# A change to a kernel

A Trainium2 kernel in Tile. Each change is traced through the code before it is run; then its result is given, and at the end why.

## The inputs

From the reference program:

~~~python
D_MODEL = 1024
BATCH = 1
SEQ = 512
DEPTH = 1
N_META = 16
GRID_W = 64
Q_BLOCK = 128
EPS = 1e-6
A_HEADS = 8
A_HEAD_DIM = 64
A_QK_WIDTH = A_HEADS * 2 * A_HEAD_DIM
A_V_WIDTH = A_HEADS * 2 * A_HEAD_DIM
B_HEADS = 8
B_KV_HEADS = 2
B_GROUP = B_HEADS // B_KV_HEADS
B_HEAD_DIM = 128
B_Q_WIDTH = B_HEADS * B_HEAD_DIM
B_KV_WIDTH = B_KV_HEADS * B_HEAD_DIM
ROPE_THETA = 10000.0
SPLITS = (A_QK_WIDTH, A_QK_WIDTH, A_V_WIDTH, B_Q_WIDTH, B_KV_WIDTH, B_KV_WIDTH, D_MODEL, D_MODEL)
IN_WIDTH = sum(SPLITS)
N_EXPERTS = 16
EXPERT_FF = 512
CAPACITY_FACTOR = 2
kernel_name = 'hybrid_diffattn_axialgqa_ecmoe_encoder'
_drawn_inputs = setup_inputs
def setup_inputs(seed: int = 0) -> dict:
    key = jax.random.key(seed)
    ks = jax.random.split(key, 24)
    f32 = jnp.float32
    def nrm(k, shape, scale):
        return jax.random.normal(k, shape, f32) * scale
    def gain(k, shape):
        return 1.0 + 0.02 * jax.random.normal(k, shape, f32)
    return {
        'x': nrm(ks[0], (BATCH, SEQ, D_MODEL), 1.0),
        'meta_tokens': nrm(ks[1], (N_META, D_MODEL), 1.0),
        'g_mix': gain(ks[2], (DEPTH, D_MODEL)),
        'w_in': nrm(ks[3], (DEPTH, D_MODEL, IN_WIDTH), D_MODEL ** -0.5),
        'lambda_q1': nrm(ks[4], (DEPTH, A_HEAD_DIM), 0.1),
        'lambda_k1': nrm(ks[5], (DEPTH, A_HEAD_DIM), 0.1),
        'lambda_q2': nrm(ks[6], (DEPTH, A_HEAD_DIM), 0.1),
        'lambda_k2': nrm(ks[7], (DEPTH, A_HEAD_DIM), 0.1),
        'g_subln': gain(ks[8], (DEPTH, 2 * A_HEAD_DIM)),
        'g_qnorm': gain(ks[9], (DEPTH, B_HEAD_DIM)),
        'g_knorm': gain(ks[10], (DEPTH, B_HEAD_DIM)),
        'w_branch_a': nrm(ks[11], (DEPTH, A_V_WIDTH, D_MODEL), A_V_WIDTH ** -0.5),
        'w_branch_b': nrm(ks[12], (DEPTH, B_Q_WIDTH, D_MODEL), B_Q_WIDTH ** -0.5),
        'w_out': nrm(ks[13], (DEPTH, D_MODEL, D_MODEL), D_MODEL ** -0.5),
        'g_ffn': gain(ks[14], (DEPTH, D_MODEL)),
        'w_router': nrm(ks[15], (DEPTH, D_MODEL, N_EXPERTS), D_MODEL ** -0.5),
        'w_gate': nrm(ks[16], (DEPTH, N_EXPERTS, D_MODEL, EXPERT_FF), D_MODEL ** -0.5),
        'w_up': nrm(ks[17], (DEPTH, N_EXPERTS, D_MODEL, EXPERT_FF), D_MODEL ** -0.5),
        'w_down': nrm(ks[18], (DEPTH, N_EXPERTS, EXPERT_FF, D_MODEL), EXPERT_FF ** -0.5),
        'g_final': gain(ks[19], (D_MODEL,)),
    }
def setup_inputs(seed=0):
    import zlib
    import numpy as np
    out = dict(_drawn_inputs(seed))
    spreads = {}
    factors = {'g_mix': 3.076,
     'lambda_k1': 3.209,
     'lambda_q2': 3.39,
     'g_subln': 4.672,
     'g_qnorm': 8.0,
     'g_knorm': 8.0,
     'g_ffn': 4.249,
     'g_final': 2.842}
    for name, (base, spread) in spreads.items():
        noise = np.random.default_rng([zlib.crc32(name.encode()), seed]).standard_normal(out[name].shape)
        drawn = base * np.exp(spread * noise) if base else spread * noise
        out[name] = __import__('jax').numpy.asarray(drawn.astype(out[name].dtype))
    for name, factor in factors.items():
        out[name] = (out[name] * factor).astype(out[name].dtype)
    return out
~~~

## The kernel

This version passes the check below.

~~~python
import math
from contextlib import ExitStack
import numpy as np
import concourse.bass as bass
import concourse.tile as tile
from concourse import mybir
from concourse._compat import with_exitstack
F32 = mybir.dt.float32
F32R = mybir.dt.float32r
U32 = mybir.dt.uint32
I32 = mybir.dt.int32
AF = mybir.ActivationFunctionType
OP = mybir.AluOpType
AX = mybir.AxisListType
PSUM = bass.MemoryType.PSUM
DRAM = bass.MemoryType.DRAM
P = 128
D = 1024
S = 512
M = 16
L = S + M
HL = L // 2
NC = D // P
NH = 8
EPS = 1e-6
GRID_W = 64
THETA = 10000.0
NE = 16
FF = 512
CAP = 2 * L // NE
LAM_INIT = 0.8 - 0.6 * math.exp(-0.0)
QT = [(128 * i, 128) for i in range(4)] + [(S, M)]
C_QA, C_KA, C_VA, C_QB, C_KB, C_VB, C_GA, C_GB = 0, 1024, 2048, 3072, 4096, 4352, 4608, 5632
def MANUAL(tc):
    return tc.manual_schedule()
def shape_constants():
    pos = np.concatenate([np.arange(M, L), np.arange(M)])
    dist = np.abs(pos[:S, None] - pos[None, :]).astype(np.float32)
    dist[:, S:] = 0.0
    bias = -4.0 * dist
    n = np.arange(S)
    row = np.concatenate([n // GRID_W, np.zeros(M)]).astype(np.float32)
    col = np.concatenate([n % GRID_W, np.zeros(M)]).astype(np.float32)
    half = 64
    inv = np.float32(THETA) ** (-np.arange(0, half, 2, dtype=np.float32) / np.float32(half))
    inv = inv.astype(np.float32)
    ar = (row[None, :] * inv[:, None]).astype(np.float32)
    ac = (col[None, :] * inv[:, None]).astype(np.float32)
    cr, sr, cc, sc = np.cos(ar), np.sin(ar), np.cos(ac), np.sin(ac)
    cosT = np.concatenate([cr, cr, cc, cc]).astype(np.float32)
    sinT = np.concatenate([-sr, sr, -sc, sc]).astype(np.float32)
    ident = np.eye(P, dtype=np.float32)
    return {"c_bias": bias, "c_cos": cosT, "c_sin": sinT, "c_ident": ident}
@with_exitstack
def block_kernel(ctx: ExitStack, tc: tile.TileContext, x, meta_tokens, g_mix, w_in,
                 lambda_q1, lambda_k1, lambda_q2, lambda_k2, g_subln, g_qnorm, g_knorm,
                 w_branch_a, w_branch_b, w_out, g_ffn, w_router, w_gate, w_up, w_down,
                 g_final, c_bias, c_cos, c_sin, c_ident, out):
    nc = tc.nc
    w_in = w_in[0]
    wa, wb, wo = w_branch_a[0], w_branch_b[0], w_out[0]
    w_router, w_gate, w_up, w_down = w_router[0], w_gate[0], w_up[0], w_down[0]
    xr = x[0]
    ctx.enter_context(MANUAL(tc))
    def bcast(ap, n):
        return bass.AP(tensor=ap.tensor, offset=ap.offset, ap=[[0, P], [1, n]])
    def column(ap, n):
        return bass.AP(tensor=ap.tensor, offset=ap.offset, ap=[[1, n], [1, 1]])
    const = ctx.enter_context(tc.tile_pool(name="const", bufs=1))
    dram = ctx.enter_context(tc.tile_pool(name="dram", bufs=1, space=DRAM))
    keep = ctx.enter_context(tc.tile_pool(name="keep", bufs=1))
    wk = ctx.enter_context(tc.tile_pool(name="wk", bufs=1))
    psum = ctx.enter_context(tc.tile_pool(name="psum", bufs=1, space=PSUM))
    acc = dram.tile([L, D], F32, name="acc")
    urow = dram.tile([L, D], F32, name="urow")
    xT = dram.tile([NC, P, L], F32, name="xT")
    ident = const.tile([P, P], F32, name="ident")
    ones = const.tile([P, 2], F32R, name="ones")
    onef = const.tile([P, 2], F32, name="onef")
    gcol = const.tile([P, 3], F32, name="gcol")
    gsub, gq, gk = gcol[:, 0:1], gcol[:, 1:2], gcol[:, 2:3]
    zero = const.tile([P, 1], F32, name="zero")
    nlam = const.tile([P, 1], F32, name="nlam")
    idxu = const.tile([CAP, NE], U32, name="idxu")
    affc = const.tile([CAP, NE], F32, name="affc")
    rows = [const.tile([2, 5 * P], F32, name=f"rows{i}") for i in range(2)]
    def pz(w=HL):
        return psum.tile([P, 512], F32, tag="z", bufs=2, name="pz")
    def psc():
        return psum.tile([P, 2, 512], F32, tag="s", bufs=2, name="psc")
    def ptr():
        return psum.tile([P, 512], F32, tag="t", bufs=2, name="ptr")
    clk = [0.0]
    tasks = []
    class Task:
        def __init__(self, gen, delay=0.0, holds=()):
            self.gen, self.ready, self.holds = gen, clk[0] + delay, set(holds)
            tasks.append(self)
        def step(self):
            try:
                delay, freed = next(self.gen)
                self.ready = clk[0] + delay
                self.holds -= set(freed)
                return True
            except StopIteration:
                tasks.remove(self)
                return False
    def tick():
        for t in list(tasks):
            if t in tasks and t.ready <= clk[0]:
                t.step()
    def flush(name):
        while True:
            held = [t for t in tasks if name in t.holds]
            if not held:
                return
            held[0].step()
    def ftile(tag, name, bufs=1, dt=F32, m=P, own=None):
        while True:
            held = [t for t in tasks if tag in t.holds and own not in t.holds]
            if len(held) < bufs:
                break
            held[0].step()
        return wk.tile([m, L], dt, tag=tag, bufs=bufs, name=name)
    def mm(out, lhsT, rhs, start, stop, **kw):
        nc.tensor.matmul(out, lhsT=lhsT, rhs=rhs, start=start, stop=stop, **kw)
        n = 1
        for d in rhs.shape[1:]:
            n *= d
        clk[0] += max(107.0, n / 2.4 + 2.5)
    def tr(out, in_):
        m = in_.shape[0]
        nc.tensor.transpose(out, in_, ident[:m, :m])
        clk[0] += m / 1.2
    def halves(ap):
        return ap.rearrange("p (a b) -> p a b", a=2)
    def chunks(ap, c=4):
        return ap.rearrange("p (c q) -> p c q", c=c)
    def half(hf):
        return slice(hf * HL, (hf + 1) * HL)
    def hi_lo(hi, lo, src):
        nc.scalar.copy(hi, src)
        nc.vector.tensor_sub(lo, src, hi.bitcast(F32))
    def rsqrt(y, a, t):
        nc.vector.tensor_scalar(y.bitcast(I32), a.bitcast(I32), -0.5, 1597463007.0, op0=OP.mult, op1=OP.add)
        nc.vector.tensor_scalar(a, a, -0.5, None, op0=OP.mult)
        for _ in range(3):
            nc.vector.tensor_mul(t, y, y)
            nc.vector.tensor_mul(t, t, a)
            nc.vector.scalar_tensor_tensor(y, t, 1.5, y, op0=OP.add, op1=OP.mult)
    def rstd_col(ss, m, n):
        c = wk.tile([P, 3], F32, tag="rs", bufs=2, name="rs")
        a, y, t = c[:m, 0:1], c[:m, 1:2], c[:m, 2:3]
        nc.vector.tensor_scalar(a, ss, 1.0 / n, EPS, op0=OP.mult, op1=OP.add)
        rsqrt(y, a, t)
        return y
    def drain(gen):
        for _ in gen:
            pass
    nc.sync.dma_start(ident, c_ident)
    u_h = keep.tile([P, NC, L], F32R, tag="u_h", name="u_h")
    u_l = keep.tile([P, NC, L], F32R, tag="u_l", name="u_l")
    stream = []
    loaded, split = {}, {}
    def load_weights(j):
        if j < len(stream) and j not in loaded:
            w, c0 = stream[j]
            raw = wk.tile([P, NC, P], F32, tag="wraw", bufs=3, name="wraw")
            nc.sync.dma_start(raw, w[:, c0:c0 + P].rearrange("(c p) f -> p c f", p=P))
            loaded[j] = raw
    def split_weights(j):
        if j < len(stream) and j not in split:
            load_weights(j)
            wh = wk.tile([P, NC, P], F32R, tag="wh", bufs=2, name="wh")
            wl = wk.tile([P, NC, P], F32R, tag="wl", bufs=2, name="wl")
            hi_lo(wh, wl, loaded[j])
            split[j] = wh, wl
            load_weights(j + 3)
    def project(j, sh, sl, evac, step=4):
        split_weights(j)
        wh, wl = split.pop(j)
        split[j] = None
        for hf in range(2):
            cs = half(hf)
            ps = pz()
            seq = [(a[:, c, :], b[:, c, cs]) for c in range(NC) for a, b in ((wh, sh), (wh, sl), (wl, sh))]
            for i, (a, b) in enumerate(seq):
                mm(ps[:, :HL], a, b, i == 0, i == len(seq) - 1)
                if i % step == step - 1 and i + 1 < len(seq):
                    yield
                if hf == 0 and i == len(seq) // 2:
                    split_weights(j + 1)
            evac(hf, cs, ps[:, :HL])
            yield
    order = []
    for h in range(NH):
        order += [("qa", w_in, C_QA + h * P), ("ka", w_in, C_KA + h * P), ("va", w_in, C_VA + h * P)]
    order += [("kb", w_in, C_KB), ("vb", w_in, C_VB), ("kb", w_in, C_KB + P), ("qb", w_in, C_QB)]
    for h in range(NH):
        if h + 1 < NH:
            order.append(("qb", w_in, C_QB + (h + 1) * P))
        if h == 0:
            order.append(("vb", w_in, C_VB + P))
        order += [("ga", w_in, C_GA + h * P), ("ya", wa, h * P)]
    for d in range(NC):
        if d == 0:
            order += [("gb", w_in, C_GB), ("gb", w_in, C_GB + P)]
        elif d > 1:
            order.append(("gb", w_in, C_GB + d * P))
        order.append(("yb", wb, d * P))
    for d in range(NC):
        order.append(("wo", wo, d * P))
    stream += [(w, c) for _, w, c in order]
    jof = {}
    seen = {}
    for j, (n, _, _) in enumerate(order):
        jof[n, seen.get(n, 0)] = j
        seen[n] = seen.get(n, 0) + 1
    sub = ExitStack()
    first = sub.enter_context(tc.tile_pool(name="first", bufs=2))
    gm = first.tile([P, D], F32, name="gm", bufs=1)
    nc.gpsimd.dma_start(gm, bcast(g_mix, D))
    hts = []
    for i, (q0, m) in enumerate(QT):
        ht = first.tile([P, D], F32, tag="ht", bufs=5, name="ht")
        nc.sync.dma_start(ht[:m], xr[q0:q0 + m, :] if q0 < S else meta_tokens)
        hts.append(ht)
    for j in range(3):
        load_weights(j)
    for i, (q0, m) in enumerate(QT):
        ht = hts[i]
        junk = first.tile([P, D], F32, tag="junk", name="junk")
        ss = first.tile([P, 1], F32, tag="ss", name="ss")
        nc.scalar.activation(junk[:m], ht[:m], AF.Square, accum_out=ss[:m])
        y = rstd_col(ss[:m], m, D)
        hn = first.tile([P, D], F32, tag="hn", name="hn")
        nc.vector.scalar_tensor_tensor(hn[:m], ht[:m], y, gm[:m], op0=OP.mult, op1=OP.mult)
        xt = first.tile([P, NC, P], F32, tag="xt", name="xt")
        for b in range(2):
            pt = ptr()
            for c in range(4):
                nc.tensor.transpose(pt[:, c * m:(c + 1) * m],
                                    ht[:m, (4 * b + c) * P:(4 * b + c + 1) * P], ident[:m, :m])
            nc.scalar.copy(xt[:, 4 * b:4 * b + 4, :m], chunks(pt[:, :4 * m]))
        nc.gpsimd.dma_start(xT[:, :, q0:q0 + m].rearrange("c p q -> p c q"), xt[:, :, :m])
        for b in range(2):
            pt = ptr()
            for c in range(4):
                nc.tensor.transpose(pt[:, c * m:(c + 1) * m],
                                    hn[:m, (4 * b + c) * P:(4 * b + c + 1) * P], ident[:m, :m])
            hi_lo(u_h[:, 4 * b:4 * b + 4, q0:q0 + m], u_l[:, 4 * b:4 * b + 4, q0:q0 + m], chunks(pt[:, :4 * m]))
    nc.vector.memset(onef, 1.0 / P)
    nc.vector.tensor_copy(ones, onef)
    nc.vector.memset(zero, 0.0)
    for r in rows:
        nc.vector.memset(r, 1.0)
    nc.gpsimd.dma_start(gsub, column(g_subln, P))
    nc.gpsimd.dma_start(gq, column(g_qnorm, P))
    nc.gpsimd.dma_start(gk, column(g_knorm, P))
    nc.vector.tensor_scalar(gsub, gsub, 1.0 - LAM_INIT, None, op0=OP.mult)
    lamv = first.tile([P, 4, 64], F32, name="lamv")
    for i, lv in enumerate((lambda_q1, lambda_k1, lambda_q2, lambda_k2)):
        nc.gpsimd.dma_start(lamv[:, i, :], bcast(lv, 64))
    lamp = first.tile([P, 2, 64], F32, name="lamp")
    lams = const.tile([P, 2], F32, name="lams")
    for i in range(2):
        nc.vector.tensor_mul(lamp[:, i, :], lamv[:, 2 * i, :], lamv[:, 2 * i + 1, :])
    nc.vector.reduce_sum(lams, lamp, axis=AX.X)
    nc.scalar.activation(lams, lams, AF.Exp)
    nc.vector.tensor_sub(nlam, lams[:, 1:2], lams[:, 0:1])
    nc.vector.tensor_scalar(nlam, nlam, -LAM_INIT, None, op0=OP.add)
    sub.close()
    biases = keep.tile([P, 2, 4, L], F32, tag="m1", name="biases")
    kbuf = keep.tile([P, 2, 2, L], F32R, tag="obf", name="kbuf")
    nc.gpsimd.dma_start(biases[:, 0], c_bias.rearrange("(i p) k -> p i k", p=P))
    oah = keep.tile([P, NH, L], F32R, tag="o_h", name="oah")
    oal = keep.tile([P, NH, L], F32R, tag="o_l", name="oal")
    st_b = ExitStack()
    at = st_b.enter_context(tc.tile_pool(name="at", bufs=1))
    pb = st_b.enter_context(tc.tile_pool(name="pb", bufs=1))
    cosT = pb.tile([P, L], F32, name="cosT")
    sinT = pb.tile([P, L], F32, name="sinT")
    nc.gpsimd.dma_start(cosT, c_cos)
    nc.gpsimd.dma_start(sinT, c_sin)
    def split_pair(tag, bufs=2):
        h = at.tile([P, L], F32R, tag=tag + "h", bufs=bufs, name=tag + "h")
        l = at.tile([P, L], F32R, tag=tag + "l", bufs=bufs, name=tag + "l")
        return h, l
    def proj_split(j, h, l):
        yield from project(j, u_h, u_l, lambda hf, cs, ps: hi_lo(h[:, cs], l[:, cs], ps))
    def values(j, v, name):
        box = {}
        def evac(hf, cs, ps):
            if hf == 0:
                box["z"] = ftile("f0", "zv", 2)
            nc.scalar.copy(box["z"][:, cs], ps)
        yield from project(j, u_h, u_l, evac)
        z = box["z"]
        vh, vl = v
        def turn():
            pt = ptr()
            for c in range(4):
                tr(pt[:, c * P:(c + 1) * P], z[:, c * P:(c + 1) * P])
            hi_lo(vh[:, :4, :], vl[:, :4, :], chunks(pt))
            yield 0, ()
            pt = ptr()
            tr(pt[:M, :P], z[:, S:])
            hi_lo(vh[:M, 4, :], vl[:M, 4, :], pt[:M, :P])
        Task(turn(), 700, ["f0", name])
    def v_tiles():
        return (at.tile([P, 5, P], F32R, tag="vh", bufs=2, name="vh"),
                at.tile([P, 5, P], F32R, tag="vl", bufs=2, name="vl"))
    def wt_tiles():
        return (at.tile([P, 4, L], F32R, tag="wth", name="wth"), at.tile([P, 4, L], F32R, tag="wtl", name="wtl"),
                at.tile([M, L], F32R, tag="wmh", name="wmh"), at.tile([M, L], F32R, tag="wml", name="wml"))
    def put_wt(wt, w, q0, m):
        th, tl, mh, ml = wt
        pt = ptr()
        for c in range(4):
            tr(pt[:, c * m:(c + 1) * m], w[:m, c * P:(c + 1) * P])
        pm = ptr()
        tr(pm[:M, :m], w[:m, S:])
        hi_lo(th[:, :, q0:q0 + m], tl[:, :, q0:q0 + m], chunks(pt[:, :4 * m]))
        hi_lo(mh[:, q0:q0 + m], ml[:, q0:q0 + m], pm[:M, :m])
    def apply_v(v, wt, hf):
        vh, vl = v
        th, tl, mh, ml = wt
        cs = half(hf)
        ps = pz()
        seq = [(a, b) for c in range(4) for a, b in (
            (vh[:, c, :], th[:, c, cs]), (vh[:, c, :], tl[:, c, cs]), (vl[:, c, :], th[:, c, cs]))]
        seq += [(vh[:M, 4, :], mh[:, cs]), (vh[:M, 4, :], ml[:, cs]), (vl[:M, 4, :], mh[:, cs])]
        for i, (a, b) in enumerate(seq):
            mm(ps[:, :HL], a, b, i == 0, i == len(seq) - 1)
        return ps[:, :HL]
    nrow = [0]
    def add_norm(sq, done, spread=None, holds=()):
        sh = ftile("sqh", "sqh", 1, F32R)
        sl = ftile("sql", "sql", 1, F32R)
        hi_lo(sh, sl, sq)
        Task(norm(sh, sl, done, spread), 2200, {"sqh", "sql", *holds})
    def norm(sh, sl, done, spread):
        row = rows[nrow[0] % 2]
        nrow[0] += 1
        for hf in range(2):
            cs = half(hf)
            ps = pz()
            mm(ps[:2, :HL], ones, sh[:, cs], True, False)
            mm(ps[:2, :HL], ones, sl[:, cs], False, True)
            nc.scalar.copy(row[:, cs], ps[:2, :HL])
        yield 1200, ("sqh", "sql")
        pt = ptr()
        for t in range(5):
            tr(pt[:, 2 * t:2 * t + 2], row[:, t * P:(t + 1) * P])
        c = wk.tile([P, 4, 5], F32, tag="nr", bufs=2, name="nr")
        a, y, t_ = c[:, 0, :], c[:, 1, :], c[:, 2, :]
        nc.vector.tensor_scalar(a, pt[:, :10].rearrange("p (t w) -> p t w", w=2)[:, :, 0], EPS, None, op0=OP.add)
        rsqrt(y, a, t_)
        if spread is None:
            done(c)
            return
        yield 2600, ()
        for hf in range(2):
            ps = pz()
            for k in range(4 * hf, 4 + hf):
                q0, m = QT[k]
                tr(ps[:, q0 % S:q0 % S + m], y[:m, k:k + 1].to_broadcast([m, P]))
            spread(hf, (slice(0, S), slice(S, L))[hf], ps[:, :(S, M)[hf]])
        done()
    def weigh(h, i, wt, combine, prev, after, tags=()):
        yield 0, ()
        w = combine()
        yield 1300, ()
        flush(prev)
        put_wt(wt, w, *QT[i])
        if after is not None:
            Task(after(), 1800, ["av", f"av{h}", *tags])
    def head_a(h, q, k, v, bias):
        qh, ql = q
        kh, kl = k
        wt = wt_tiles()
        flush(f"v{h}")
        def finish():
            o = ftile("f2", "oa", own=f"av{h}")
            sq = ftile("f3", "sqa", own=f"av{h}")
            for hf in range(2):
                ps = apply_v(v, wt, hf)
                nc.scalar.copy(o[:, half(hf)], ps)
                nc.scalar.activation(sq[:, half(hf)], ps, AF.Square)
                if hf == 0:
                    yield 0, ()
            def spread(hf, cs, rb):
                nc.vector.scalar_tensor_tensor(o[:, cs], o[:, cs], gsub, rb, op0=OP.mult, op1=OP.mult)
            add_norm(sq, lambda: hi_lo(oah[:, h, :], oal[:, h, :], o), spread, ["f2", "oa"])
        for i, (q0, m) in enumerate(QT):
            pss = [psc(), psc()]
            for hf in range(2):
                cs = half(hf)
                for n, (a, b) in enumerate(((qh, kh), (qh, kl), (ql, kh))):
                    for mp in range(2):
                        rs = slice(64 * mp, 64 * mp + 64)
                        mm(pss[mp][:m, hf, :HL], a[rs, q0:q0 + m], b[rs, cs], n == 0, n == 2)
            ls = at.tile([P, 4], F32, tag="ls", bufs=3, name="ls")
            pp = []
            for mp in range(2):
                sn = at.tile([P, L], F32, tag="sn", bufs=4, name="sn")
                nm = at.tile([P, 1], F32, tag="nm", bufs=4, name="nm")
                if i < 4:
                    bi = halves(bias[:, i, :])
                else:
                    bi = bass.AP(tensor=zero.tensor, offset=zero.offset,
                                 ap=[list(zero.ap[0]), [0, 2], [0, HL]])[:m]
                nc.vector.tensor_tensor_reduce(halves(sn[:m]), pss[mp][:m, :, :HL], bi, -0.125, 1e30,
                                               op0=OP.add, op1=OP.min, accum_out=nm[:m])
                nc.scalar.activation(sn[:m], sn[:m], AF.Exp, bias=nm[:m], scale=-1.0, accum_out=ls[:m, mp:mp + 1])
                pp.append(sn)
            def combine(ls=ls, pp=pp, m=m):
                nc.vector.reciprocal(ls[:m, 2:4], ls[:m, 0:2])
                nc.vector.tensor_scalar(pp[1][:m], pp[1][:m], ls[:m, 3:4], nlam[:m], op0=OP.mult, op1=OP.mult)
                nc.vector.scalar_tensor_tensor(pp[0][:m], pp[0][:m], ls[:m, 2:3], pp[1][:m],
                                               op0=OP.mult, op1=OP.add)
                return pp[0]
            hold = f"w{h}_{i}"
            Task(weigh(h, i, wt, combine, "av", finish if i == 4 else None, ("f2", "f3")),
                 2800, ["sn", hold])
            yield
    def proj_a(h, got):
        q = split_pair("q")
        k = kbuf[:, h % 2, 0, :], kbuf[:, h % 2, 1, :]
        v = v_tiles()
        got[h] = q, k, v
        yield from proj_split(jof["qa", h], *q)
        yield from proj_split(jof["ka", h], *k)
        yield from values(jof["va", h], v, f"v{h}")
    def mix(main, fill, steps, total):
        start = clk[0]
        for i, _ in enumerate(main):
            while fill is not None and clk[0] < start + (i + 1) * total / steps:
                try:
                    next(fill)
                except StopIteration:
                    fill = None
                tick()
        while fill is not None:
            try:
                next(fill)
            except StopIteration:
                fill = None
            tick()
    got = {}
    for _ in proj_a(0, got):
        tick()
    sc = P ** -0.5
    def rope(j, g, out_hl, cols, name=None):
        box = {}
        def evac(hf, cs, ps):
            if hf == 0:
                box["z"] = ftile("f0", "zb", 2)
                box["sq"] = ftile("f1", "sqb")
            z, sq = box["z"], box["sq"]
            nc.scalar.activation(z[:, cs], ps, AF.Copy, scale=g)
            nc.scalar.activation(sq[:, cs], ps, AF.Square)
        yield from project(j, u_h, u_l, evac)
        z, sq = box["z"], box["sq"]
        hi, lo = out_hl
        def rot(zp):
            yield 2600, ()
            nc.gpsimd.tensor_mul(zp, zp, sinT)
            nc.vector.tensor_mul(z, z, cosT)
            yield 1700, ()
            nc.vector.tensor_add(z, z, zp)
            if cols is not None:
                hi_lo(hi, lo, z)
        if cols is None:
            def spread(hf, cs, rb):
                if hf == 0:
                    flush("r" + name)
                nc.vector.tensor_mul(z[:, cs], z[:, cs], rb)
                nc.scalar.copy(hi[:, cs], z[:, cs])
                nc.vector.tensor_sub(lo[:, cs], z[:, cs], hi[:, cs].bitcast(F32))
            add_norm(sq, lambda: None, spread, ["f0", name])
        else:
            def done(c):
                nc.vector.tensor_scalar(cols[:, 0, :], c[:, 1, :], sc, None, op0=OP.mult)
                nc.vector.tensor_scalar(cols[:, 1, :], c[:, 1, :], -sc, None, op0=OP.mult)
            add_norm(sq, done, None, [name])
        zp = ftile("f1", "zp")
        for a, b in ((0, 32), (32, 0), (64, 96), (96, 64)):
            nc.scalar.dma_start(zp[a:a + 32], z[b:b + 32])
        Task(rot(zp), 0, ["f0", "f1", "r" + name, name])
    kb = [(pb.tile([P, L], F32R, name=f"kbh{n}"), pb.tile([P, L], F32R, name=f"kbl{n}")) for n in range(2)]
    vb = [None, None]
    qb = {}
    def proj_k(n):
        yield from rope(jof["kb", n], gk, kb[n], None, f"k{n}")
    def proj_v(n):
        vb[n] = v_tiles()
        yield from values(jof["vb", n], vb[n], f"vb{n}")
    def proj_q(h):
        q = split_pair("q")
        cols = at.tile([P, 2, 5], F32, tag="cols", bufs=2, name="cols")
        qb[h] = q, cols
        yield from rope(jof["qb", h], gq, q, cols, f"q{h}")
    def chain(*gens):
        for g in gens:
            yield from g
    T_PROJ = 48 * 112.5
    T_A = 8 * 5 * 12 * 112.5 / 8 + 2500 + 3400 + 1200
    T_B = T_A - 5 * 6 * 112.5 - 600
    for h in range(NH):
        if h + 1 < NH:
            nc.gpsimd.tensor_scalar(biases[:, (h + 1) % 2], biases[:, h % 2], 0.5, None, op0=OP.mult)
            fill = proj_a(h + 1, got)
            total = 3 * T_PROJ + 545
        else:
            fill = chain(proj_k(0), proj_v(0), proj_k(1), proj_q(0))
            total = 4 * T_PROJ + 3000
        mix(head_a(h, *got[h], biases[:, h % 2]), fill, 5, total + T_A)
    obf = keep.tile([P, NH, L], F32, tag="obf", name="obf")
    m1 = keep.tile([P, NC, L], F32, tag="m1", name="m1")
    def head_b(h):
        (qh, ql), cols = qb[h]
        flush(f"q{h}")
        if h % 4 == 0:
            flush(f"k{h // 4}")
        kh, kl = kb[h // 4]
        v = vb[h // 4]
        wt = wt_tiles()
        def finish():
            if h % 4 == 0:
                flush(f"vb{h // 4}")
            for hf in range(2):
                nc.scalar.copy(obf[:, h, half(hf)], apply_v(v, wt, hf))
                if hf == 0:
                    yield 0, ()
        for i, (q0, m) in enumerate(QT):
            ps = psc()
            for hf in range(2):
                cs = half(hf)
                for n, (a, b) in enumerate(((qh, kh), (qh, kl), (ql, kh))):
                    mm(ps[:m, hf, :HL], a[:, q0:q0 + m], b[:, cs], n == 0, n == 2)
            nm = at.tile([P, 2], F32, tag="nmb", bufs=2, name="nmb")
            ls = at.tile([P, 4], F32, tag="ls", bufs=3, name="ls")
            p = at.tile([P, L], F32, tag="sn", bufs=4, name="pb")
            nc.vector.tensor_reduce(nm[:m, 0:1], ps[:m, :, :HL], axis=AX.XY, op=OP.max)
            nc.vector.tensor_mul(nm[:m, 1:2], nm[:m, 0:1], cols[:m, 1, i:i + 1])
            nc.scalar.activation(halves(p[:m]), ps[:m, :, :HL], AF.Exp, bias=nm[:m, 1:2],
                                 scale=cols[:m, 0, i:i + 1], accum_out=ls[:m, 0:1])
            def combine(ls=ls, p=p, m=m):
                nc.vector.reciprocal(ls[:m, 1:2], ls[:m, 0:1])
                nc.vector.tensor_scalar(p[:m], p[:m], ls[:m, 1:2], None, op0=OP.mult)
                return p
            Task(weigh(h, i, wt, combine, "av", finish if i == 4 else None), 1900, ["sn"])
            yield
    def gate(j, tag="f2", bufs=1):
        box = {}
        def evac(hf, cs, ps):
            if hf == 0:
                box["g"] = ftile(tag, "gate", bufs)
            nc.scalar.activation(box["g"][:, cs], ps, AF.Tanh, scale=0.5)
        yield from project(j, u_h, u_l, evac)
        return box["g"]
    def branch_a(d):
        g = yield from gate(jof["ga", d])
        def evac(hf, cs, ps):
            nc.vector.scalar_tensor_tensor(m1[:, d, cs], g[:, cs], 1.0, ps, op0=OP.add, op1=OP.mult)
        if d == 0:
            flush("av7")
            flush("oa")
        yield from project(jof["ya", d], oah, oal, evac)
    gates_b = {}
    def gate_b(d):
        gates_b[d] = yield from gate(jof["gb", d], *(("f0", 2) if d == 1 else ("f2", 1)))
    for h in range(NH):
        if h + 1 < NH:
            fill = chain(proj_q(h + 1), *([proj_v(1)] if h == 0 else []), branch_a(h))
        else:
            fill = chain(branch_a(h), gate_b(0))
        mix(head_b(h), fill, 5, (3 + (h == 0)) * T_PROJ + T_B)
    def through(gen):
        for _ in gen:
            tick()
    through(gate_b(1))
    flush("sn")
    flush("av")
    assert not tasks
    st_b.close()
    pc = ctx.enter_context(tc.tile_pool(name="pc", bufs=1))
    mg_h = pc.tile([P, NC, L], F32R, tag="mg_h", name="mg_h")
    mg_l = pc.tile([P, NC, L], F32R, tag="mg_l", name="mg_l")
    obh = keep.tile([P, NH, L], F32R, tag="o_h", name="obh")
    obl = keep.tile([P, NH, L], F32R, tag="o_l", name="obl")
    for h in range(NH):
        hi_lo(obh[:, h, :], obl[:, h, :], obf[:, h, :])
    for d in range(NC):
        if d not in gates_b:
            drain(gate_b(d))
        g = gates_b[d]
        box = {}
        def evac(hf, cs, ps):
            if hf == 0:
                box["t"] = ftile("f3", "ybt")
            t = box["t"]
            nc.vector.scalar_tensor_tensor(t[:, cs], g[:, cs], 1.0, ps, op0=OP.add, op1=OP.mult)
            nc.vector.tensor_add(t[:, cs], t[:, cs], m1[:, d, cs])
            nc.scalar.activation(mg_h[:, d, cs], t[:, cs], AF.Copy, scale=0.5)
            nc.vector.scalar_tensor_tensor(mg_l[:, d, cs], t[:, cs], 0.5, mg_h[:, d, cs].bitcast(F32),
                                           op0=OP.mult, op1=OP.subtract)
        drain(project(jof["yb", d], obh, obl, evac))
    wrf = pc.tile([P, NC, NE], F32, name="wrf")
    nc.gpsimd.dma_start(wrf, w_router.rearrange("(c p) e -> p c e", p=P))
    gfc = pc.tile([P, NC], F32, name="gfc")
    nc.gpsimd.dma_start(gfc, bass.AP(tensor=g_ffn.tensor, offset=g_ffn.offset, ap=[[1, P], [P, NC]]))
    wr = pc.tile([P, NC, 2 * NE], F32R, name="wr")
    for c in range(NC):
        nc.vector.tensor_scalar(wrf[:, c, :], wrf[:, c, :], gfc[:, c:c + 1], None, op0=OP.mult)
    hi_lo(wr[:, :, :NE], wr[:, :, NE:], wrf)
    h2T = keep.tile([P, NC, L], F32, tag="m1", name="h2T")
    plg = psc()
    pss = psc()
    routed = []
    def route(d):
        box = {}
        def tiles():
            xt = ftile("f0", "xt2", 2)
            nc.gpsimd.dma_start(xt, xT[d])
            hh = ftile("sqh", "hh", 1, F32R)
            hl = ftile("sql", "hl", 1, F32R)
            qq = ftile("f2", "qq")
            qh = ftile("f1", "qqh", 1, F32R)
            ql = ftile("f3", "qql", 1, F32R)
            return xt, hh, hl, qq, qh, ql
        f, e = d == 0, d == NC - 1
        def sums(hf):
            cs = half(hf)
            xt, hh, hl, qq, qh, ql = box["t"]
            if not e:
                nc.tensor.matmul(plg[:2 * NE, hf, :HL], lhsT=wr[:, d, :], rhs=hh[:, cs], start=f, stop=False)
            nc.tensor.matmul(plg[:NE, hf, :HL], lhsT=wr[:, d, :NE], rhs=hl[:, cs], start=False, stop=False,
                             skip_group_check=True)
            if e:
                nc.tensor.matmul(plg[:2 * NE, hf, :HL], lhsT=wr[:, d, :], rhs=hh[:, cs], start=False, stop=True)
            nc.tensor.matmul(pss[:2, hf, :HL], lhsT=ones, rhs=qh[:, cs], start=f, stop=False)
            nc.tensor.matmul(pss[:2, hf, :HL], lhsT=ones, rhs=ql[:, cs], start=False, stop=e)
        def evac(hf, cs, ps):
            if hf == 0:
                box["t"] = tiles()
            xt, hh, hl, qq, qh, ql = box["t"]
            nc.vector.tensor_add(h2T[:, d, cs], ps, xt[:, cs])
            hi_lo(hh[:, cs], hl[:, cs], h2T[:, d, cs])
            nc.scalar.activation(qq[:, cs], h2T[:, d, cs], AF.Square)
            hi_lo(qh[:, cs], ql[:, cs], qq[:, cs])
            routed.append(lambda: sums(hf))
        return evac
    for d in range(NC):
        g = project(jof["wo", d], mg_h, mg_l, route(d))
        for n, _ in enumerate(g):
            if n in (0, 2) and routed and d:
                routed.pop(0)()
    for r in routed:
        r()
    TQ, NT = 88, 6
    lgT = ftile("f0", "lgT", 2, m=2 * NE)
    ssT = ftile("f1", "ssT", m=2)
    nc.scalar.copy(halves(lgT), plg[:2 * NE, :, :HL])
    nc.vector.tensor_copy(halves(ssT), pss[:2, :, :HL])
    pt = ptr()
    W = 2 * NE + 2
    for t in range(NT):
        nc.tensor.transpose(pt[:TQ, t * W:t * W + 2 * NE], lgT[:, t * TQ:(t + 1) * TQ], ident[:2 * NE, :2 * NE])
        nc.tensor.transpose(pt[:TQ, t * W + 2 * NE:(t + 1) * W], ssT[:, t * TQ:(t + 1) * TQ], ident[:2, :2])
    ptv = pt[:TQ, :NT * W].rearrange("p (t w) -> p t w", t=NT)
    lg = pc.tile([TQ, NT, NE], F32, name="lg")
    cc = pc.tile([TQ, 4, NT], F32, name="cc")
    rs, mx, sm = cc[:, 1, :], cc[:, 2, :], cc[:, 3, :]
    nc.vector.tensor_scalar(cc[:, 0, :], ptv[:, :, 2 * NE], float(P) / D, EPS, op0=OP.mult, op1=OP.add)
    rsqrt(rs, cc[:, 0, :], mx)
    def wide(ap):
        return ap.unsqueeze(2).to_broadcast([TQ, NT, NE])
    nc.scalar.copy(lg, ptv[:, :, NE:2 * NE])
    nc.vector.tensor_add(lg, lg, ptv[:, :, :NE])
    nc.vector.tensor_mul(lg, lg, wide(rs))
    nc.vector.tensor_reduce(mx, lg, axis=AX.X, op=OP.max)
    nc.vector.tensor_sub(lg, lg, wide(mx))
    nc.scalar.activation(lg, lg, AF.Exp)
    nc.vector.reduce_sum(sm, lg, axis=AX.X)
    nc.vector.reciprocal(sm, sm)
    nc.vector.tensor_mul(lg, lg, wide(sm))
    affT = ftile("f2", "affT", m=NE)
    pf = psc()
    for t in range(NT):
        nc.tensor.transpose(pf[:NE, t // 3, (t % 3) * TQ:(t % 3 + 1) * TQ], lg[:, t, :], ident[:TQ, :TQ])
    nc.vector.tensor_copy(affT[:, M:M + HL], pf[:NE, 0, :HL])
    nc.scalar.copy(affT[:, M + HL:], pf[:NE, 1, :HL - M])
    nc.scalar.copy(affT[:, :M], pf[:NE, 1, HL - M:HL])
    mats = []
    for e in range(NE):
        if e == 0:
            mats += [(w_gate[0], NC, FF), (w_up[0], NC, FF)]
        if e + 1 < NE:
            mats.append((w_gate[e + 1], NC, FF))
        mats.append((w_down[e], 4, D))
        if e + 1 < NE:
            mats.append((w_up[e + 1], NC, FF))
    ring = [(keep, "u_h"), (keep, "u_l"), (keep, "o_h"), (keep, "o_l"), (keep, "obf"), (pc, "mg_h"), (pc, "mg_l"),
            (keep, "m1")]
    raws = {}
    def load_mat(n):
        if n < len(mats) and n not in raws:
            src, kc, f = mats[n]
            pool, tag = ring[n % len(ring)]
            raw = pool.tile([P, kc, f], F32, tag=tag, name="raw")
            nc.sync.dma_start(raw, src.rearrange("(c p) f -> p c f", p=P))
            raws[n] = raw.rearrange("p c f -> p (c f)")
    for n in range(7):
        load_mat(n)
    gf = wk.tile([P, D], F32, tag="wraw", bufs=3, name="gf")
    nc.gpsimd.dma_start(gf, bcast(g_ffn, D))
    for t in range(NT):
        h2 = pc.tile([TQ, D], F32, tag="xa", bufs=2, name="h2")
        u2 = pc.tile([TQ, D], F32, tag="xb", bufs=2, name="u2")
        for b in range(2):
            pt = ptr()
            for c in range(4):
                nc.tensor.transpose(pt[:TQ, c * P:(c + 1) * P], h2T[:, 4 * b + c, t * TQ:(t + 1) * TQ], ident)
            nc.scalar.copy(h2[:, 512 * b:512 * b + 512], pt[:TQ, :])
        nc.scalar.activation(u2, h2, AF.Copy, scale=rs[:, t:t + 1])
        nc.gpsimd.tensor_mul(u2, u2, gf[:TQ])
        n = TQ if t + 1 < NT else S - t * TQ
        for src, dst in ((h2, acc), (u2, urow)):
            nc.gpsimd.dma_start(dst[M + t * TQ:M + t * TQ + n, :], src[:n])
            if n < TQ:
                nc.gpsimd.dma_start(dst[:M, :], src[n:])
    rounds = (CAP + 7) // 8
    vals = pc.tile([NE, rounds * 8], F32, name="vals")
    idx = pc.tile([NE, rounds * 8], U32, name="idx")
    for r in range(rounds):
        rsl = slice(8 * r, 8 * r + 8)
        nc.vector.max(vals[:, rsl], affT)
        nc.vector.max_index(idx[:, rsl], vals[:, rsl], affT)
        if r + 1 < rounds:
            nc.vector.match_replace(affT, vals[:, rsl], affT, -1.0)
    idxf = pc.tile([NE, rounds * 8], F32, name="idxf")
    nc.vector.tensor_copy(idxf, idx)
    pt = ptr()
    nc.tensor.transpose(pt[:CAP, :NE], idxf[:, :CAP], ident[:NE, :NE])
    nc.vector.tensor_copy(idxu, pt[:CAP, :NE])
    pt = ptr()
    nc.tensor.transpose(pt[:CAP, :NE], vals[:, :CAP], ident[:NE, :NE])
    nc.vector.tensor_copy(affc, pt[:CAP, :NE])
    pieces = {}
    nsplit = [0]
    def split_piece(k):
        n, i = divmod(k, 4)
        if n >= len(mats) or k in pieces:
            return
        load_mat(n)
        src = raws[n][:, 1024 * i:1024 * (i + 1)]
        if k % 4 < 2:
            hi = wk.tile([P, 1024], F32R, tag="wh", bufs=2, name="eh")
            lo = wk.tile([P, 1024], F32R, tag="wl", bufs=2, name="el")
        else:
            hi = pc.tile([P, 1024], F32R, tag="xa", bufs=2, name="eh2")
            lo = pc.tile([P, 1024], F32R, tag="xb", bufs=2, name="el2")
        hi_lo(hi, lo, src)
        pieces[k] = hi, lo
        if i == 3:
            load_mat(n + len(ring))
    LOOK = 3
    xsplit = {}
    def gather(e):
        if e >= NE:
            return
        xs = wk.tile([CAP, D], F32, tag="wraw", bufs=3, name="xs")
        nc.gpsimd.indirect_dma_start(out=xs, out_offset=None, in_=urow,
                                     in_offset=bass.IndirectOffsetOnAxis(ap=idxu[:, e:e + 1], axis=0))
        xsplit[e] = xs
    def spread_x(e):
        if e >= NE:
            return
        xs = xsplit[e]
        xh = wk.tile([P, NC, CAP], F32R, tag="f0", bufs=2, name="xh")
        xl = wk.tile([P, NC, CAP], F32R, tag=("f1", "f2")[e % 2], name="xl")
        for b in range(2):
            pt = ptr()
            for c in range(4):
                nc.tensor.transpose(pt[:, c * CAP:(c + 1) * CAP],
                                    xs[:, (4 * b + c) * P:(4 * b + c + 1) * P], ident[:CAP, :CAP])
            hi_lo(xh[:, 4 * b:4 * b + 4, :], xl[:, 4 * b:4 * b + 4, :], chunks(pt[:, :4 * CAP]))
        xsplit[e] = xh, xl
    kpos = [0]
    def ffn1(e, ps):
        xh, xl = xsplit[e]
        for i in range(4):
            k = kpos[0]
            kpos[0] += 1
            split_piece(k)
            split_piece(k + 1)
            hi, lo = pieces.pop(k)
            for j in range(2):
                c = 2 * i + j
                fs = slice(j * FF, (j + 1) * FF)
                for n, (a, b) in enumerate(((xh, hi), (xl, hi), (xh, lo))):
                    nc.tensor.matmul(ps[:CAP], lhsT=a[:, c, :], rhs=b[:, fs],
                                     start=(c == 0 and n == 0), stop=(c == NC - 1 and n == 2))
            for r in range(2, LOOK + 1):
                split_piece(k + r)
    def ffn2(hh, hl, py):
        for c in range(4):
            k = kpos[0]
            kpos[0] += 1
            split_piece(k)
            split_piece(k + 1)
            hi, lo = pieces.pop(k)
            for f in range(2):
                fs = slice(512 * f, 512 * f + 512)
                for n, (a, b) in enumerate(((hh, hi), (hl, hi), (hh, lo))):
                    nc.tensor.matmul(py[f][:CAP], lhsT=a[:, c, :], rhs=b[:, fs],
                                     start=(c == 0 and n == 0), stop=(c == 3 and n == 2))
            for r in range(2, LOOK + 1):
                split_piece(k + r)
    def pmoe(tag, bufs=1):
        return psum.tile([P, 512], F32, tag=tag, bufs=bufs, name="pm")
    for k in range(LOOK + 1):
        split_piece(k)
    gather(0)
    gather(1)
    spread_x(0)
    pgs = {0: psc()}
    ffn1(0, pgs[0][:, 0, :])
    ffn1(0, pgs[0][:, 1, :])
    for e in range(NE):
        pg = pgs.pop(e)
        hid = ftile("sqh", "hid", m=CAP)
        nc.scalar.activation(hid[:, :FF], pg[:CAP, 0, :], AF.Silu)
        nc.vector.tensor_mul(hid[:, :FF], hid[:, :FF], pg[:CAP, 1, :])
        if e + 1 < NE:
            spread_x(e + 1)
            gather(e + 2)
            pgs[e + 1] = psc()
            ffn1(e + 1, pgs[e + 1][:, 0, :])
        hh = wk.tile([P, 4, CAP], F32R, tag="sql", name="hh2")
        hl = wk.tile([P, 4, CAP], F32R, tag="f3", name="hl2")
        pt = ptr()
        for c in range(4):
            nc.tensor.transpose(pt[:, c * CAP:(c + 1) * CAP], hid[:, c * P:(c + 1) * P], ident[:CAP, :CAP])
        hi_lo(hh, hl, chunks(pt[:, :4 * CAP]))
        py = [pz(), pz()]
        ffn2(hh, hl, py)
        ys = wk.tile([CAP, D], F32, tag="wraw", bufs=3, name="ys")
        for f in range(2):
            nc.scalar.activation(ys[:, 512 * f:512 * f + 512], py[f][:CAP], AF.Copy, scale=affc[:, e:e + 1])
        nc.gpsimd.indirect_dma_start(out=acc, out_offset=bass.IndirectOffsetOnAxis(ap=idxu[:, e:e + 1], axis=0),
                                     in_=ys, in_offset=None, compute_op=OP.add)
        if e + 1 < NE:
            ffn1(e + 1, pgs[e + 1][:, 1, :])
    gl = wk.tile([P, D], F32, tag="wraw", bufs=3, name="gl")
    nc.scalar.dma_start(gl, bcast(g_final, D))
    for i in range(4):
        pool, tag = ring[i]
        ht = pool.tile([P, D], F32, tag=tag, name="fh")
        nc.sync.dma_start(ht, acc[M + i * P:M + (i + 1) * P, :])
        ot = pc.tile([P, D], F32, tag="xa", bufs=2, name="fo")
        ss = wk.tile([P, 1], F32, tag="ss3", bufs=2, name="ss3")
        nc.scalar.activation(ot, ht, AF.Square, accum_out=ss)
        y = rstd_col(ss, P, D)
        nc.vector.scalar_tensor_tensor(ot, ht, y, gl, op0=OP.mult, op1=OP.mult)
        nc.sync.dma_start(out[0, i * P:(i + 1) * P, :], ot)
_INS = ['x', 'meta_tokens', 'g_mix', 'w_in', 'lambda_q1', 'lambda_k1', 'lambda_q2', 'lambda_k2',
        'g_subln', 'g_qnorm', 'g_knorm', 'w_branch_a', 'w_branch_b', 'w_out', 'g_ffn', 'w_router',
        'w_gate', 'w_up', 'w_down', 'g_final']
_OUTS = [((1, S, D), 'float32')]
def kernel(**inputs):
    import concourse.bacc as bacc
    from concourse.bass_utils import run_bass_kernel_spmd
    nc = bacc.Bacc("TRN2", target_bir_lowering=False, num_devices=1)
    arrays, args = {}, []
    feed = [(n, inputs[n]) for n in _INS] + list(shape_constants().items())
    for name, value in feed:
        a = np.ascontiguousarray(value)
        arrays[f"in_{name}_dram"] = a
        args.append(nc.dram_tensor(f"in_{name}_dram", a.shape, mybir.dt.from_np(a.dtype), kind="ExternalInput").ap())
    for i, (shape, dtype) in enumerate(_OUTS):
        dt = mybir.dt.from_np(np.dtype(dtype))
        args.append(nc.dram_tensor(f"out_{i}_dram", shape, dt, kind="ExternalOutput").ap())
    with tile.TileContext(nc) as tc:
        block_kernel(tc, *args)
    r = run_bass_kernel_spmd(nc, [arrays], core_ids=[0])
    return r.results[0]["out_0_dram"]
~~~

## The check

Each version is built for the chip and then run in the instruction-level simulator with its race detector on. The run must end, and the outputs must be finite and agree with the reference within bounds. A version can fail by a data race, a semaphore race, a deadlock, NaN or inf, wrong values, a read of memory that it has not written, or a refusal by the build. The simulator fills memory that was never written with NaN and refuses most reads of bytes that still belong to an earlier tile. Tile gives a tile its slot at its first write; tiles of one tag take their slots in the order in which the code first writes them, while other ready work may be reordered; a deadlock over slots is found when the kernel is built. The race detector takes semaphore waits and drains, with what follows from them, as order. Queue order serves between TensorE's matmuls and transposes, except in the row-tile case below; on another engine it does not order a compute instruction's write after an earlier compute instruction's read, whatever the distance. It also counts as data races, when nothing orders them, two engines on one PSUM bank and 32-partition quadrant, reads included; two matmuls from different row tiles of one tiling mode into one bank and quadrant; and two Pool instructions in which different Q7 cores both read or both write the same 16 partitions, the cores being counted from each operand's start partition. A wait on an engine's compute instruction covers its earlier compute instructions. Most reads of SBUF or PSUM bytes last written under another tensor's name are refused, padding included.

## Change 1, to the kernel above

~~~diff
--- before.py
+++ after.py
@@ -83,7 +83,10 @@
     nlam = const.tile([P, 1], F32, name="nlam")
     idxu = const.tile([CAP, NE], U32, name="idxu")
     affc = const.tile([CAP, NE], F32, name="affc")
-    rows = [const.tile([2, 5 * P], F32, name=f"rows{i}") for i in range(2)]
+    rows = [const.tile([2, L - 256], F32, name=f"rows{i}") for i in range(2)]
+    cols5 = [const.tile([P, 3, 5], F32, name=f"cols5{i}") for i in range(2)]
+    sel = const.tile([P, 2, 2], F32R, name="sel")
+    self32 = const.tile([P, 2, 2], F32, name="self32")
     def pz(w=HL):
         return psum.tile([P, 512], F32, tag="z", bufs=2, name="pz")
     def psc():
@@ -195,12 +198,12 @@
     order = []
     for h in range(NH):
         order += [("qa", w_in, C_QA + h * P), ("ka", w_in, C_KA + h * P), ("va", w_in, C_VA + h * P)]
-    order += [("kb", w_in, C_KB), ("vb", w_in, C_VB), ("kb", w_in, C_KB + P), ("qb", w_in, C_QB)]
+    order += [("kb", w_in, C_KB), ("qb", w_in, C_QB), ("vb", w_in, C_VB)]
     for h in range(NH):
         if h + 1 < NH:
             order.append(("qb", w_in, C_QB + (h + 1) * P))
-        if h == 0:
-            order.append(("vb", w_in, C_VB + P))
+        if h in (0, 1):
+            order.append((("kb", w_in, C_KB + P), ("vb", w_in, C_VB + P))[h])
         order += [("ga", w_in, C_GA + h * P), ("ya", wa, h * P)]
     for d in range(NC):
         if d == 0:
@@ -252,8 +255,12 @@
     nc.vector.memset(onef, 1.0 / P)
     nc.vector.tensor_copy(ones, onef)
     nc.vector.memset(zero, 0.0)
-    for r in rows:
-        nc.vector.memset(r, 1.0)
+    nc.vector.memset(self32, 0.0)
+    for b in range(2):
+        nc.vector.memset(self32[:, b, b:b + 1], 1.0 / P)
+    nc.vector.tensor_copy(sel, self32)
+    for c in cols5:
+        nc.vector.memset(c, 1.0)
     nc.gpsimd.dma_start(gsub, column(g_subln, P))
     nc.gpsimd.dma_start(gq, column(g_qnorm, P))
     nc.gpsimd.dma_start(gk, column(g_knorm, P))
@@ -340,26 +347,28 @@
         hi_lo(sh, sl, sq)
         Task(norm(sh, sl, done, spread), 2200, {"sqh", "sql", *holds})
     def norm(sh, sl, done, spread):
-        row = rows[nrow[0] % 2]
+        i = nrow[0] % 2
         nrow[0] += 1
-        for hf in range(2):
-            cs = half(hf)
-            ps = pz()
-            mm(ps[:2, :HL], ones, sh[:, cs], True, False)
-            mm(ps[:2, :HL], ones, sl[:, cs], False, True)
-            nc.scalar.copy(row[:, cs], ps[:2, :HL])
-        yield 1200, ("sqh", "sql")
+        row, c = rows[i], cols5[i]
+        ps = pz()
+        seq = [(b, x[:, cs], n) for b, cs, n in ((1, slice(256, L), L - 256), (0, slice(0, 256), 256))
+               for x in (sh, sl)]
+        for k, (b, x, n) in enumerate(seq):
+            mm(ps[:2, :n], sel[:, b, :], x, k == 0, k == 3, skip_group_check=True)
+        nc.scalar.copy(row, ps[:2, :L - 256])
+        yield 900, ("sqh", "sql")
         pt = ptr()
-        for t in range(5):
-            tr(pt[:, 2 * t:2 * t + 2], row[:, t * P:(t + 1) * P])
-        c = wk.tile([P, 4, 5], F32, tag="nr", bufs=2, name="nr")
+        for t, (o, n) in enumerate(((0, 128), (128, 128), (256, 16))):
+            tr(pt[:n, 2 * t:2 * t + 2], row[:, o:o + n])
         a, y, t_ = c[:, 0, :], c[:, 1, :], c[:, 2, :]
-        nc.vector.tensor_scalar(a, pt[:, :10].rearrange("p (t w) -> p t w", w=2)[:, :, 0], EPS, None, op0=OP.add)
+        nc.vector.tensor_scalar(a[:, :4].rearrange("p (b t) -> p b t", b=2),
+                                pt[:, :4].rearrange("p (t b) -> p b t", b=2), EPS, None, op0=OP.add)
+        nc.vector.tensor_scalar(a[:M, 4:5], pt[:M, 5:6], EPS, None, op0=OP.add)
         rsqrt(y, a, t_)
         if spread is None:
             done(c)
             return
-        yield 2600, ()
+        yield 2800, ()
         for hf in range(2):
             ps = pz()
             for k in range(4 * hf, 4 + hf):
@@ -513,8 +522,8 @@
             fill = proj_a(h + 1, got)
             total = 3 * T_PROJ + 545
         else:
-            fill = chain(proj_k(0), proj_v(0), proj_k(1), proj_q(0))
-            total = 4 * T_PROJ + 3000
+            fill = chain(proj_k(0), proj_q(0), proj_v(0))
+            total = 3 * T_PROJ + 1500
         mix(head_a(h, *got[h], biases[:, h % 2]), fill, 5, total + T_A)
     obf = keep.tile([P, NH, L], F32, tag="obf", name="obf")
     m1 = keep.tile([P, NC, L], F32, tag="m1", name="m1")
@@ -573,10 +582,10 @@
         gates_b[d] = yield from gate(jof["gb", d], *(("f0", 2) if d == 1 else ("f2", 1)))
     for h in range(NH):
         if h + 1 < NH:
-            fill = chain(proj_q(h + 1), *([proj_v(1)] if h == 0 else []), branch_a(h))
+            fill = chain(proj_q(h + 1), *([(proj_k, proj_v)[h](1)] if h < 2 else []), branch_a(h))
         else:
             fill = chain(branch_a(h), gate_b(0))
-        mix(head_b(h), fill, 5, (3 + (h == 0)) * T_PROJ + T_B)
+        mix(head_b(h), fill, 5, (3 + (h < 2)) * T_PROJ + T_B)
     def through(gen):
         for _ in gen:
             tick()
~~~

### Trace

1. The diff, hunk by hunk.
   - `rows` shrinks from `[2, 640]` to `[2, 272]`. New bufs=1 const tiles are `cols5` (two of `[P, 3, 5]` F32), `sel` (F32R `[P, 2, 2]`) and `self32`.
   - `order`: the tail becomes `kb, qb, vb`. `kb` 1 moves into head 0 of branch B and `vb` 1 into head 1.
   - Setup: the memset of `rows` goes; memsets of `self32` and `cols5` and the copy to `sel` come.
   - `norm`: one `pz` bank, four matmuls, three transposes in place of five, and persistent `cols5` in place of the `wk` tag `nr`.
   - `mix` fills: the last A head gets `proj_k(0), proj_q(0), proj_v(0)`; B heads 0 and 1 get `proj_k(1)` and `proj_v(1)`, with new totals.

2. Space: `rows` falls by 2 × 368 × 4 = 2944 bytes a partition and `nr` loses 2 × 80. `cols5` adds 2 × 60 and the selectors 2 × 16, before padding. There is no growth to sum.

3. Does the new weight order match consumption? `project(j)` splits j+1, so the two must agree. Tail: `kb0, qb0, vb0` against `chain(proj_k(0), proj_q(0), proj_v(0))`. h=0: `qb1, kb1, ga0, ya0` against `proj_q(1), proj_k(1), branch_a(0)`. h=1: `qb2, vb1, ga1, ya1` against `proj_q(2), proj_v(1), branch_a(1)`. h=2: `qb3, ga2, ya2`. `jof` counts by name, so `("kb", 1)` and `("vb", 1)` point at the moved entries. It agrees.

4. Are `kb[1]` and `vb[1]` ready for head 4? `head_b(4)` runs `flush("k1")`, and its `finish` runs `flush("vb1")`; both projections were issued during heads 0 and 1. `vb[1]` takes the second slot of `vh`/`vl`, last held by `got[7]`. Its readers are in `av7`, which `branch_a(0)` flushes, ahead of `proj_v(1)` in head 1. Closed.

5. Could the order k0, q0, v0 block on `f0`? Both tasks of k0 hold `f0` (`["f0", name]` and `["f0", "f1", ...]`). `ftile("f0", ..., 2)` steps held tasks until fewer than two remain, so the third allocation makes progress. The k `spread` flushes `rk0` before using `z`; `rot` is a different generator, so none re-enters itself. Closed.

6. The sums. `sel[:, b, :]` has 1/128 in column b and zero in the other, from `nc.vector.memset(self32[:, b, b:b + 1], 1.0 / P)` after the zero memset, then the copy to F32R. Trip k=0: b=1, columns 256..527, n=272, start. Row 1 gets the sums, row 0 zeros. k=1 adds the low part. k=2 and 3: b=0, columns 0..255, n=256, without start; row 0 gains its sums and row 1 gains zeros. The first matmul covers all 272 columns, so every later column finds its bit set, and the Trainium skill's PSUM page says such a write then accumulates. 272 × 4 = 1088 bytes fit one bank. The scalar copy reads `ps[:2, :272]`, all written. Closed.

7. The transposes. t=0 puts positions 0..127 in column 0 and 256..383 in column 1; t=1 puts 128..255 in column 2 and 384..511 in column 3; t=2 puts zeros in column 4 and positions 512..527 in column 5, on 16 partitions only. `"p (t b) -> p b t"` sends column 2t+b to `a` index 2b+t: index 0 = column 0, 1 = column 2, 2 = column 1, 3 = column 3. That is the order of `QT`. `a[:M, 4:5]` takes column 5. The mapping is right and no unwritten PSUM is read.

8. Who writes `a[16:, 4]`? In `norm`, nobody before `rsqrt`: the writes are `a[:, :4]` and `a[:M, 4:5]`. The value comes from the setup memset to 1.0. Is it still 1.0 at later calls? `rsqrt` holds `nc.vector.tensor_scalar(a, a, -0.5, None, op0=OP.mult)`, in place over all of `a`, `[128, 5]`. The tile is persistent and never refilled, so in partitions 16..127 column 4 goes 1.0, -0.5, 0.25, -0.125, once per use of that tile. Formerly the `nr` column was rewritten in full each call.

9. What does a negative `a` give? Calls alternate tiles by `nrow[0] % 2`. Eight A heads, two `kb` and eight `qb` make 18 calls, nine per tile. Call 0 on tile 0 sees 1.0: finite. Call 2 (A head 2) sees -0.5, bits 0xBF000000, signed -1090519040. The first line of `rsqrt` makes -0.5 × that = 545259520, plus 1597463007 (fp32 1597463040) = 2142722560. The fp32 infinity pattern is 0x7F800000 = 2139095040. The result lies above it and below 2^31, so `y` is a NaN bit pattern in column 4, partitions 16..127. The Newton lines `tensor_mul(t, y, y)` and `scalar_tensor_tensor(y, ...)` read it and write NaN.
   Call 3 does the same on tile 1. On the fourth use of a tile, -0.125 is signed -1107296256; the sum 2151111168 exceeds int32, which gives a NaN if it saturates. The finding stands from call 2 in any case.

10. Does the NaN reach the output? `spread` for k=4 reads `y[:16, 4:5]` only. `done` copies `c[:, 1, :]` over all partitions into `cols`, carrying NaN into `cols[16:, :, 4]`, but `head_b` reads `cols[:m, ..., i:i + 1]` with m=16 at i=4. Nothing finite is contaminated, so the output itself stays right. The NaN is nonetheless computed and re-read by vector instructions on the way, in whole-tile operands.

11. Persistent `cols5` across calls: could call n+2 overwrite `y` before the spread of call n? `f2`/`oa` stay held through each A head's norm, so the next head's `finish` first steps it. For k, the `sqh`/`sql` holds free early, but two further norms lie whole projections of 5.4 µs each apart, against a delay of 2800. `nr` had the same two slots. Tile orders the accesses as traced. Closed.

12. Weighing. Order, PSUM accumulation, mapping and space all close. The one fault is certain on every schedule: from the third norm on, the stale `a[16:, 4]` is negative and `rsqrt` makes NaN in padding. The output does not consume it, so the remaining doubt is whether NaN in intermediate vector results stops the run. The check lists NaN or inf as a failure of its own, so the forecast is a NaN met on the way, in `rsqrt` at A head 2.

Verdict before the run: it produces NaN or inf (chance of passing: 23 in 100).

### Result

The version produced NaN or inf.

~~~text
NonfiniteError: cols50_84 has 112 nan elements, 17.5%
~~~

## Trying a fix

Steps 8 and 9 found it. `cols50_84` is tile 0 of `cols5`; 112 is partitions 16 to 127 of column 4, and 17.5% makes the operand 640 elements, one `[P, 5]` view. A repair must refill the padding of `a` before every `rsqrt`.

~~~diff
--- before.py
+++ after.py
@@ -364,4 +364,5 @@
         nc.vector.tensor_scalar(a[:, :4].rearrange("p (b t) -> p b t", b=2),
                                 pt[:, :4].rearrange("p (t b) -> p b t", b=2), EPS, None, op0=OP.add)
+        nc.vector.memset(a[:, 4:5], 1.0)
         nc.vector.tensor_scalar(a[:M, 4:5], pt[:M, 5:6], EPS, None, op0=OP.add)
         rsqrt(y, a, t_)
~~~

Each call now sets column 4 to 1.0 before its 16 live values replace the padding there, so `rsqrt` starts from a positive number everywhere and stays finite. No tile grows. Tile orders the memset against earlier readers of the persistent tile. The remaining risk is a later fault that the early stop hid, in the moved `kb` and `vb` projections or in the grouped sums; the trace closes both. Chance of passing: 88 in 100.

The patched version passed the check.

The pass confirms that refilling the padding cures the NaN at its source; the patched version was not run on a chip. The patch keeps the whole change and adds one small Vector memset per norm. It also leaves the setup memset of `cols5` redundant. "A repair must refill the padding of `a`" goes too far: running `rsqrt` on column 4 over its 16 live partitions only would also leave the padding alone.

## Why change 1 failed

The rule comes from the check and the message: a NaN that a vector instruction reads in an F32 operand on the way is a failure of its own, also in padding that no output reads. In the earlier kernel the columns of `row` past `L` held 1.0 and `nc.vector.tensor_scalar(a, pt[:, :10]...` rewrote all of `a` each call, so no value outlived its use. By the code only the checker objects: `y[:m, k:k + 1]` and `cols[:m, ...]` never read that padding.

The trace in hindsight. Steps 8 and 9 decided it: the unwritten remainder of `a`, and the bit arithmetic at the second use of a tile. Their numbers hold when recounted. One clause is false: step 12's "from the third norm on, the stale `a[16:, 4]` is negative" goes too far, since by step 8's own sequence the third use of each tile (the fifth and sixth norms) finds 0.25, which gives a finite result; the fault at the third norm stands. Step 9's "if it saturates" is a guess about a later use on which nothing rests. The first result settles the doubt of step 12: a NaN in padding that no output reads still stops the run. The patched version passed, so no second fault was hidden behind it.

To carry over. When a scratch tile rewritten on every call becomes persistent and is refilled only in part, follow the unrefreshed elements through each in-place operation over several calls, even if no output reads them.
